# A change to a kernel

A Trainium2 kernel in Tile for eight cores. Each change is traced through the code before it is run; then its result is given, and at the end why.

## The inputs

From the reference program:

~~~python
D_MODEL = 2048
BATCH = 1
SEQ = 256
DEPTH = 2
GRID_W = 64
CTX_LEN = 256
N_MIXERS = 3
EXPAND = 2
D_BRANCH = EXPAND * D_MODEL
FNET_GROUPS = 16
FNET_GROUP_DIM = D_BRANCH // FNET_GROUPS
ATTN_HEAD_DIM = 64
ATTN_Q_HEADS = D_BRANCH // ATTN_HEAD_DIM
ATTN_KV_HEADS = 8
ATTN_GROUP = ATTN_Q_HEADS // ATTN_KV_HEADS
WINDOW = 128
ATTN_BLOCK = 128
ROPE_BASE = 10000.0
GMLP_CHUNK = 128
GMLP_GROUPS = 16
GMLP_GROUP_DIM = D_BRANCH // GMLP_GROUPS
EPS = 1e-6
NEG_INF = -1e30
kernel_name = 'hybrid_fnet_swa_gmlp_prefix_dit'
_drawn_inputs = setup_float32
def setup_float32(seed: int = 0) -> dict:
    key = jax.random.key(0)
    ks = jax.random.split(key, 18)
    n_of = [len(range(m, DEPTH, N_MIXERS)) for m in range(N_MIXERS)]
    kvw2 = 2 * ATTN_KV_HEADS * ATTN_HEAD_DIM
    def nrm(k, shape, s):
        return jax.random.normal(k, shape, jnp.float32) * s
    return {
        'x': nrm(ks[0], (BATCH, SEQ, D_MODEL), 1.0),
        'c': nrm(ks[1], (BATCH, D_MODEL), 1.0),
        'ctx': nrm(ks[2], (BATCH, CTX_LEN, D_MODEL), 1.0),
        'c_ctx': nrm(ks[3], (D_MODEL,), 1.0),
        'norm_g': 1.0 + nrm(ks[4], (DEPTH, D_MODEL), 0.02),
        'ada_w': nrm(ks[5], (DEPTH, D_MODEL, 3 * D_MODEL), 0.5 * D_MODEL ** -0.5),
        'ada_b': nrm(ks[6], (DEPTH, 3 * D_MODEL), 0.02),
        'w_out': nrm(ks[7], (DEPTH, D_BRANCH, D_MODEL), D_BRANCH ** -0.5),
        'fnet_w_in': nrm(ks[8], (n_of[0], D_MODEL, 2 * D_BRANCH), D_MODEL ** -0.5),
        'fnet_w_mix': nrm(ks[9], (n_of[0], FNET_GROUPS, FNET_GROUP_DIM, FNET_GROUP_DIM), FNET_GROUP_DIM ** -0.5),
        'attn_w_in': nrm(ks[10], (n_of[1], D_MODEL, 2 * D_BRANCH + kvw2), D_MODEL ** -0.5),
        'attn_sink': nrm(ks[11], (n_of[1], ATTN_Q_HEADS), 0.5),
        'gmlp_w_in': nrm(ks[12], (n_of[2], D_MODEL, 3 * D_BRANCH), D_MODEL ** -0.5),
        'gmlp_w_s': nrm(ks[13], (n_of[2], GMLP_GROUPS, GMLP_CHUNK, GMLP_CHUNK), GMLP_CHUNK ** -0.5),
        'gmlp_b_s': 1.0 + nrm(ks[14], (n_of[2], GMLP_GROUPS, GMLP_CHUNK), 0.02),
        'gmlp_ln_g': 1.0 + nrm(ks[15], (n_of[2], D_BRANCH), 0.02),
        'gmlp_ln_b': nrm(ks[16], (n_of[2], D_BRANCH), 0.02),
        'final_g': 1.0 + nrm(ks[17], (D_MODEL,), 0.02),
    }
def setup_float32(seed=0):
    import zlib
    import numpy as np
    out = dict(_drawn_inputs(seed))
    spreads = {}
    factors = {'ctx': 4.084, 'norm_g': 8.0, 'ada_b': 4.499, 'attn_sink': 8.0, 'final_g': 2.823}
    for name, (base, spread) in spreads.items():
        noise = np.random.default_rng([zlib.crc32(name.encode()), seed]).standard_normal(out[name].shape)
        drawn = base * np.exp(spread * noise) if base else spread * noise
        out[name] = __import__('jax').numpy.asarray(drawn.astype(out[name].dtype))
    for name, factor in factors.items():
        out[name] = (out[name] * factor).astype(out[name].dtype)
    return out
def setup_inputs():
    return {k: jnp.asarray(v).astype(jnp.bfloat16) for k, v in setup_float32(0).items()}
~~~

## The kernel

This version passes the check below. Parts that the changes do not touch are left out, as marked.

~~~python
import numpy as np
import ml_dtypes
import concourse.bass as bass
from concourse import mybir
BF = mybir.dt.bfloat16
HF = mybir.dt.float16
F32 = mybir.dt.float32
AF = mybir.ActivationFunctionType
OP = mybir.AluOpType
AXL = mybir.AxisListType
AX = ("core_a", "core_b", "hbm")
GROUPS = [list(range(8))]
EPS = 1e-6
D = 2048
# ... lines 15 to 56 left out
def kernel(tc, ins, outs):
    nc = tc.nc
    sync, act, dve, pe, pool = nc.sync, nc.scalar, nc.vector, nc.tensor, nc.gpsimd
    pid = sync.partition_id()
    ch_h, ch_b, ch_f = _consts()
    t_h = nc.inline_tensor(ch_h, name="const_h")
# ... lines 63 to 68 left out
    ):
        NB = {"A": 2, "B": 4, "W": 2}
        def psum(tag, shape=(128, 512), dt=F32):
            return ps.tile(list(shape), dt, tag=tag, name="ps" + tag, bufs=NB[tag])
        class Exchanges:
            def __init__(self, outs):
                self.block = tc.collective(replica_groups=GROUPS, shared_outs=[o[:] for o in outs], sems=len(outs))
                self.cc = self.block.__enter__()
                self.due = []
            def cast(self, out, in_, **kind):
                sem = self.cc.sems[len(self.due)]
                inc = self.cc.remote_dma_broadcast_einops(out, in_, remote_sem=sem, **kind)
                self.due.append((sem, inc, out))
                return self.cc.last_trigger
            def take(self, n):
                sem, inc, out = self.due[n]
                self.cc.wait_inc(sem, inc, acquire=[out])
            def close(self):
                self.block.__exit__(None, None, None)
        AG = "R p f -> S p R f"
        A2A = "R p S f -> S p R f"
        def after(d, o):
            tc.add_manual_dep(d.ins, o.ins.name, mybir.DependencyInfo(mybir.DependencyClass.Sync, mybir.DependencyReason.DATA),
                              reason="leaves the DMA queues to an exchange")
        gate = [None]
        depth = [0]
        big = []
        def load(out, in_, bulk=True):
            d = sync.dma_start(out=out, in_=in_)
            if gate[0] is not None:
                after(d, gate[0])
                gate[0] = None
            if bulk:
                if depth[0] and len(big) >= depth[0]:
                    after(d, big[-depth[0]])
                big.append(d)
            return d
# ... lines 106 to 111 stand in the diff
        cv = sb.tile([128, 2, 2], BF, name="cv")
        CH = sb.tile([128, ch_h.shape[1]], HF, name="CH")
        CB = sb.tile([128, ch_b.shape[1]], BF, name="CB")
        IDF = sb.tile([128, 128], F32, name="IDF")
        VR = sb.tile([48, 128], BF, name="VR")
        VR2 = sb.tile([10, 128], BF, name="VR2")
        ab, ng = ins["ada_b"], ins["norm_g"]
        with nc.allow_non_contiguous_dma(reason="512 elements"):
            act.dma_start(out=cv[:, :, 0], in_=ins["c"][0, :].rearrange("(k p) -> p k", p=128))
            act.dma_start(out=cv[:, :, 1], in_=ins["c_ctx"][:].rearrange("(k p) -> p k", p=128))
        act.dma_start(out=CH[:, 0:128], in_=t_h[:, 0:128])
# ... lines 123 to 125 left out
        CS = CH[:, 128:1152].rearrange("p (m f) -> p m f", m=2)
        IDH = CH[:, 0:128]
        ROT = CH[:, 1152:1280]
        COS, SIN = CH[:, 1280:1536], CH[:, 1536:1792]
        COSQ, SINQ = CH[:, 1792:2048], CH[:, 2048:2304]
        SELM, SELS = CH[:, 2304:2432], CH[:, 2432:2560]
        IDB, ONEB = CB[:, 0:128], CB[:, 128:256]
        MASK = CB[:, 256:1280].rearrange("p (b f) -> p b f", b=2)
        ada = ins["ada_w"]
        def load_ada(layer, c0):
            t = sb.tile([128, 2, 1024], BF, tag="ada", name="ada", bufs=6)
            load(t[:], ada[layer, :, c0 : c0 + 1024].rearrange("(k p) f -> p k f", p=128))
            return t
        own = [ab[0:1, bass.ds(pid * 256 + 4096, 256)]]
# ... lines 140 to 152 stand in the diff
        XJ = sb.tile([64, 2, D], HF, tag="hT1", name="XJ")
        XN, junk = XJ[:, 0], XJ[:, 1].bitcast(BF)
        act.activation(junk[:, 0:1024], X[:, 0:1024], AF.Square, accum_out=ss[:, 0:1])
        mh = sb.tile([128, 1], F32, name="mh")
        dve.memset(mh[:], -0.5)
        dve.tensor_tensor_reduce(out=junk[:, 1024:], in0=X[:, 1024:], in1=X[:, 1024:], scale=1.0, scalar=0.0,
                                 op0=OP.mult, op1=OP.add, accum_out=ss[:, 1:2])
        rx = sb.tile([64, 1], F32, name="rx")
        dve.tensor_tensor(out=rx[:], in0=ss[:, 0:1], in1=ss[:, 1:2], op=OP.add)
        dve.tensor_scalar(out=rx[:], in0=rx[:], scalar1=1.0 / D, scalar2=EPS, op0=OP.mult, op1=OP.add)
        pool.tensor_tensor(out=rx[:], in0=rx[:], in1=mh[0:64], op=OP.pow)
        xnT = sb.tile([128, 2, 16, 32], HF, tag="s2a", name="xnT")
        XT = [sb.tile([128, 2, 8, 8, 32], HF, tag="w16b", name="XT", bufs=2) for s in range(2)]
        for hf in range(2):
            dve.tensor_scalar(out=XN[:, hf * 1024 : hf * 1024 + 1024], in0=X[:, hf * 1024 : hf * 1024 + 1024],
                              scalar1=rx[:], scalar2=None, op0=OP.mult)
        pts = []
        for hf in range(2):
            pt = psum("B", (128, 8, 64), HF)
            for k in range(8):
# ... lines 173 to 184 stand in the diff
                    pe.matmul(out[:, j, :], tiles[:, k, (t0 + j) * 128 : (t0 + j) * 128 + 128], sv[:, k, :],
# ... lines 186 to 229 stand in the diff
                    next(fill, None)
                for t in range(2):
                    pe.matmul(pu[t][:], hT[s][:, k, t * 128 : t * 128 + 128], WU[:, k, :], start=(k == 0), stop=(k == 15))
        U = [sb.tile([128, 2, 512], HF, tag="U", name="U") for s in range(2)]
        PQ = [sb.tile([128, 2, 2, 2, 256], HF, tag="q8", name="PQ", bufs=2) for s in range(2)]
        SZ = [sb.tile([128, 4, 256], HF, tag="SZ", name="SZ") for s in range(2)]
        Y = [sb.tile([128, 4, 256], HF, tag="Y", name="Y") for s in range(2)]
        def u_ev(s, pu):
            act.copy(U[s][:, 0], pu[0][:])
            (act.copy if s else dve.tensor_copy)(U[s][:, 1], pu[1][:])
        def z_pair(s, zp):
            pz = psum("A", (128, 2, 256))
            for i in range(2):
                zt = zp * 2 + i
                for k in range(16):
                    pe.matmul(pz[:, i], WZ[:, k, zt * 128 : zt * 128 + 128], hT[s][:, k, :], start=(k == 0), stop=(k == 15))
            act.activation(SZ[s][:, zp * 2 : zp * 2 + 2], pz[:], AF.Silu)
        def dft(s):
            for g in range(2):
                for ct in range(2):
                    pp = psum("B")
                    for m in range(2):
                        c0 = g * 256 + ct * 128
                        pe.matmul(pp[:], U[s][:, m, c0 : c0 + 128], CS[:, m], start=(m == 0), stop=(m == 1))
                    act.copy(PQ[s][:, g, ct].rearrange("p i n -> p (i n)"), pp[:])
        def mix(s):
            for g in range(2):
                pf = psum("B", (128, 2, 256))
                for dt in range(2):
                    n = 0
                    for ct in range(2):
                        for i in range(2):
                            c0 = g * 256 + dt * 128
                            pe.matmul(pf[:, dt], M4[:, ct, i, c0 : c0 + 128], PQ[s][:, g, ct, i], start=(n == 0), stop=(n == 3))
                            n += 1
                dve.tensor_tensor(out=Y[s][:, 2 * g : 2 * g + 2], in0=pf[:], in1=SZ[s][:, 2 * g : 2 * g + 2], op=OP.mult)
        M4 = sb.tile([128, 2, 2, 512], HF, name="M4")
        def fold():
            for ct in range(2):
                for i in range(2):
                    pm = psum("B")
                    for k in range(2):
                        pe.matmul(pm[:], CS[:, k, i * 256 + ct * 128 : i * 256 + ct * 128 + 128],
                                  WM[:, k].rearrange("p g d -> p (g d)"), start=(k == 0), stop=(k == 1))
                    act.activation(M4[:, ct, i], pm[:], AF.Copy, scale=1.0 if i == 0 else -1.0)
        xT = sb.tile([128, 2, 512], F32, name="xT")
        def resid():
            for m in range(2):
                px = psum("B", (128, 512), BF)
                for t in range(4):
                    pe.transpose(px[:, t * 128 : t * 128 + 128], XO[:, t, m * 128 : m * 128 + 128], IDB)
                act.copy(xT[:, m], px[:])
        def w_out0(s, m, fill=None):
            if True:
                for r2 in range(4):
                    pp = psum("AB"[r2 % 2], (128, 2, 256))
                    for rr in range(2):
                        c0 = (r2 * 2 + rr) * 256 + m * 128
                        for k in range(4):
                            if fill is not None and k % 2 == 0:
                                next(fill, None)
# ... lines 291 to 343 stand in the diff
        ada_g0 = [load_ada(0, 4096), load_ada(0, 5120)]
        ada_s1 = [load_ada(1, 0), load_ada(1, 1024)]
        ada_c1 = [load_ada(1, 2048), load_ada(1, 3072)]
        WKV = sb.tile([128, 16, 128], BF, name="WKV")
        WQ = sb.tile([128, 16, 512], BF, name="WQ")
        with nc.allow_non_contiguous_dma(reason="64 columns"):
            load_cols(WKV[:, :, 0:64], w_at, 0, 16, pid * 64 + 4096)
            load_cols(WKV[:, :, 64:128], w_at, 0, 16, pid * 64 + 4608)
        for k in range(0, 16, 4):
            load_cols(WQ, w_at, k, k + 4, pid * 512)
        load(CB[:, 256:], t_b[:, 256:], False)
        load(IDF[:], t_f[:], False)
        FGB = sb.tile([128, 256], BF, name="FGB")
        load(FGB[:], ins["final_g"][:].unsqueeze(0).to_broadcast([128, 256]), False)
        SK = sb.tile([128, 8], BF, name="SK")
        load(SK[:], ins["attn_sink"][0:1, :].to_broadcast([128, 8]), False)
        x1T = sb.tile([128, 2, 512], F32, name="x1T")
        H1 = [sb.tile([128, 8, 2, 256], HF, tag="hT%d" % s, name="H1") for s in range(2)]
        epsc = sb.tile([128, 1], F32, name="epsc")
        dve.memset(epsc[:], EPS)
        ones8 = sb.tile([128, 128], F32, name="ones8")
        dve.memset(ones8[:], 1.0)
        mo = sb.tile([128, 3, 2, 2], F32, name="mo")
        sqs = [None, None]
        sq8 = [sb.tile([128, 8, 2], F32, name="sq8") for s in range(2)]
        def ada_fill(out, tiles, step):
            n = 0
            for i, ts in enumerate(tiles):
                for hf in range(2):
                    for j in range(8):
                        for k in range(2):
                            pe.matmul(out[:, i * 16 + hf * 8 + j, :], ts[hf][:, k, j * 128 : j * 128 + 128], sv[:, k, :],
                                      start=(k == 0), stop=(k == 1))
                        n += 1
                        if n % step == 0:
                            yield
        def modulation(pa, part):
            dve.tensor_copy(part[:].rearrange("p s (i f) -> p s i f", i=3),
                            pa[:].rearrange("p (i s t) v -> p s i (t v)", i=3, s=8))
        def modulation2(got):
            dve.tensor_reduce(out=mo[:].rearrange("p i t v -> p (i t v)"), in_=got[:].rearrange("p r f -> p f r"),
                              axis=AXL.X, op=OP.add)
            vb = VT[:, 48:54].rearrange("p (i t) -> p i t", i=3).unsqueeze(3).to_broadcast([128, 3, 2, 2])
            dve.tensor_tensor(out=mo[:], in0=mo[:], in1=vb, op=OP.add)
            vg = VT[:, 56:58].unsqueeze(2).to_broadcast([128, 2, 2])
            dve.scalar_tensor_tensor(out=mo[:, 2], in0=mo[:, 2], scalar=1.0, in1=vg, op0=OP.add, op1=OP.mult)
        def reduce_x1(s, m):
# ... lines 391 to 393 left out
            if True:
                p = pr[s][m]
                t4 = sb.tile([128, 4, 256], HF, tag="t4", name="t4")
                dve.tensor_tensor(out=t4[:], in0=p[:, 0:4], in1=p[:, 4:8], op=OP.add)
                t2 = sb.tile([128, 2, 256], HF, tag="w1", name="t2", bufs=7)
                dve.tensor_tensor(out=t2[:], in0=t4[:, 0:2], in1=t4[:, 2:4], op=OP.add)
                t1 = sb.tile([128, 256], F32, tag="w1", name="t1", bufs=7)
                dve.tensor_tensor(out=t1[:], in0=t2[:, 0], in1=t2[:, 1], op=OP.add)
                xo = x1T[:, m, s * 256 : s * 256 + 256]
                dve.scalar_tensor_tensor(out=xo, in0=t1[:], scalar=mo[:, 0, m, s : s + 1],
                                         in1=xT[:, m, s * 256 : s * 256 + 256], op0=OP.mult, op1=OP.add)
                sq = sb.tile([128, 256], BF, tag="sq", name="sq", bufs=2)
                act.activation(sq[:], xo, AF.Square)
                out.append(sq)
        def sumsq(s):
            psq = psum("W", (128, 2))
            for t in range(2):
# ... lines 411 to 417 stand in the diff
            dve.tensor_reduce(out=rs[:], in_=sq8[s][:].rearrange("p r t -> p t r"), axis=AXL.X, op=OP.add)
            dve.tensor_scalar(out=rs[:], in0=rs[:], scalar1=1.0 / D, scalar2=EPS, op0=OP.mult, op1=OP.add)
            pool.tensor_tensor(out=rs[:], in0=rs[:], in1=mh[:].to_broadcast([128, 2]), op=OP.pow)
            dg = sb.tile([128, 2, 128], F32, tag="w1", name="dg", bufs=7)
            for t in range(2):
                dve.tensor_scalar(out=dg[:, t], in0=IDF[:], scalar1=rs[:, t : t + 1], scalar2=None, op0=OP.mult)
            return dg
        def norm_h2(s, dg):
            rinv = psum("W", (128, 256))
            pe.matmul(rinv[:], ones8[:], dg[:].rearrange("p t q -> p (t q)"), start=True, stop=True)
            h1 = sb.tile([128, 2, 256], HF, tag="w1", name="h1", bufs=7)
            for m in range(2):
                t = sb.tile([128, 256], F32, tag="w1", name="h1t", bufs=7)
                dve.scalar_tensor_tensor(out=t[:], in0=x1T[:, m, s * 256 : s * 256 + 256], scalar=mo[:, 2, m, s : s + 1],
                                         in1=rinv[:], op0=OP.mult, op1=OP.mult)
                dve.tensor_scalar(out=h1[:, m], in0=t[:], scalar1=mo[:, 1, m, s : s + 1], scalar2=None, op0=OP.add)
            ex.cast(H1[s][:].rearrange("p r m n -> p r (m n)"), h1[:].rearrange("p m n -> p (m n)"), repeat=AG)
        po = [[sb.tile([128, 8, 256], HF, tag="pp", name="po", bufs=4) for m in range(2)] for s in range(2)]
        pr = [[sb.tile([128, 8, 256], HF, tag="pr", name="pr", bufs=2) for m in range(2)] for s in range(2)]
        got = sb.tile([128, 8, 12], F32, name="agot1")
        part = sb.tile([128, 8, 12], F32, name="apart1")
        ex = Exchanges([pr[0][0], pr[0][1], got, sq8[0], H1[0]])
        pa = psum("W", (128, 48, 2))
# ... lines 441 to 445 left out
        pu = [psum("B"), psum("B")]
        for k in range(8):
            for _ in range(3):
                next(fill, None)
            u_mm(1, pu, k, k + 1, fill)
        for _ in fill:
            pass
        modulation(pa, part)
        ex.cast(got[:], part[:], rearrange=A2A)
        for n in range(3):
            ex.take(n)
        u_mm(1, pu, 8, 16)
        modulation2(got)
        reduce_x1(0, 0)
        reduce_x1(0, 1)
        u_ev(1, pu)
        WZ1 = sb.tile([128, 16, 512], BF, tag="w16a", name="WZ1")
        for k in range(0, 16, 4):
# ... lines 464 to 472 stand in the diff
        ex.take(4)
        ex.close()
        mix(1)
        WO1 = sb.tile([128, 32, 256], BF, tag="w16c", name="WO1")
        for k in range(0, 32, 8):
            load(WO1[:, k : k + 8], ins["w_out"][1, k * 128 : k * 128 + 1024, bass.ds(pid * 256, 256)].rearrange("(k p) f -> p k f", p=128))
        gotg = sb.tile([128, 8, 4], F32, name="gotg")
        partg = sb.tile([128, 8, 4], F32, name="partg")
        ex = Exchanges([pr[1][0], pr[1][1], gotg, sq8[1], H1[1]])
        pa = psum("W", (128, 16, 2))
        fill = ada_fill(pa, (ada_g1,), 1)
        w_out0(1, 0)
        ex.cast(pr[1][0][:], po[1][0][:], rearrange=A2A)
        w_out0(1, 1, fill)
        ex.cast(pr[1][1][:], po[1][1][:], rearrange=A2A)
        for _ in fill:
            pass
        dve.tensor_copy(partg[:].rearrange("p s f -> p (s f)"), pa[:].rearrange("p j v -> p (j v)"))
# ... lines 491 to 496 stand in the diff
        QR = sb.tile([128, 4, 256], HF, tag="s2b", name="QR")
        SZ1 = sb.tile([128, 4, 256], F32, tag="ada", name="SZ1", bufs=6)
        def rope(dst, src, cos, sin):
            pr_ = psum("W", (128, 256))
            pe.matmul(pr_[:], ROT, src, start=True, stop=True)
            ta = sb.tile([128, 256], HF, tag="w1", name="ropa", bufs=7)
            tb = sb.tile([128, 256], F32, tag="w1", name="ropb", bufs=7)
            dve.tensor_tensor(out=ta[:], in0=src, in1=cos, op=OP.mult)
            dve.tensor_tensor(out=tb[:], in0=pr_[:], in1=sin, op=OP.mult)
            dve.tensor_tensor(out=dst, in0=ta[:], in1=tb[:], op=OP.add)
        kb = sb.tile([128, 256], HF, name="kb")
        def kv(s):
            pk = psum("B", (128, 256))
            for k in range(16):
                pe.matmul(pk[:], WKV[:, k, :], H1[s][:, k // 2, k % 2, :], start=(k == 0), stop=(k == 15))
# ... lines 512 to 525 stand in the diff
            for k in range(16):
                if fill is not None:
                    next(fill, None)
                pe.matmul(pq[:], WQ[:, k, p * 128 : p * 128 + 128], H1[0][:, k // 2, k % 2, :], start=(k == 0), stop=(k == 15))
            qb = sb.tile([128, 256], HF, tag="qb", name="qb", bufs=2)
            act.copy(qb[:], pq[:])
            qbs[p] = qb
        def q_rope(p):
            rope(QR[:, p], qbs[p][:], COSQ, SINQ)
        pzs = [None] * 4
        def z1_mm(p, k0=0, k1=16):
            if k0 == 0:
                pzs[p] = psum("A", (128, 256))
            pz = pzs[p]
            for k in range(k0, k1):
                pe.matmul(pz[:], WZ1[:, k, p * 128 : p * 128 + 128], H1[0][:, k // 2, k % 2, :], start=(k == 0), stop=(k == 15))
            if k1 < 16:
                return
            act.activation(SZ1[:, p], pz[:], AF.Silu)
# ... lines 545 to 551 stand in the diff
                              axis=AXL.X, op=OP.add)
            dve.tensor_tensor(out=g1[:], in0=g1[:], in1=VT[:, 54:56].unsqueeze(2).to_broadcast([128, 2, 2]), op=OP.add)
# ... lines 554 to 562 stand in the diff
                for t in range(2):
                    pe.transpose(px[:, t, m * 128 : m * 128 + 128], x1T[:, m, t * 128 : t * 128 + 128], IDF[:])
            act.copy(X1N[:], px[:])
        NM = sb.tile([128, 4, 2, 128], BF, name="NM")
        pool.memset(NM[:], 0.0)
        MT = sb.tile([128, 4, 256], BF, tag="s2a", name="MT")
# ... lines 569 to 588 stand in the diff
            for b in range(2):
                for e in range(2):
                    rows = slice(64 * e, 64 * e + 64)
                    pe.matmul(pscs[e][:, b], QR[rows, p, b * 128 : b * 128 + 128], KT[rows, 256:512], start=True, stop=True)
            for e in range(2):
                dve.tensor_reduce(out=mc[:, :, e], in_=pscs[e][:], axis=AXL.X, op=OP.max)
            dve.scalar_tensor_tensor(out=NM[:, p].rearrange("p b (e r) -> p b e r", e=2)[:, :, :, 0], in0=mc[:], scalar=-1.0,
                                     in1=NX[:, p], op0=OP.mult, op1=OP.min)
            dve.tensor_tensor(out=ES[:, p], in0=NM[:, p].rearrange("p b (e r) -> p b e r", e=2)[:, :, :, 0],
                              in1=SKF[:, 2 * p : 2 * p + 2].unsqueeze(1).to_broadcast([128, 2, 2]), op=OP.add)
        def maxima2(p):
            pm = psum("W", (128, 2, 128), BF)
            for b in range(2):
                pe.transpose(pm[:, b], NM[:, p, b], IDB)
            act.copy(MT[:, p], pm[:].rearrange("p b q -> p (b q)"))
            act.activation(ES[:, p], ES[:, p], AF.Exp)
        Y1 = sb.tile([128, 4, 256], HF, name="Y1")
        YG = [sb.tile([128, 8, 256], HF, tag="pp", name="YG", bufs=4) for p in range(4)]
        PTs = [None] * 4
        def scores(p):
            PT = sb.tile([128, 2, 4, 256], HF, tag="q8", name="PT", bufs=2)
            PTs[p] = PT
            for kp in range(2):
                pst = [psum("B", (128, 2, 256)) for _ in range(2)]
                for e in range(2):
                    rows = slice(64 * e, 64 * e + 64)
                    pe.matmul(pst[e][:], SELM[rows, :], MT[rows, p].unsqueeze(1).to_broadcast([64, 2, 256]), start=True, stop=False)
                for t in range(2):
                    kt = kp * 2 + t
                    for e in range(2):
                        rows = slice(64 * e, 64 * e + 64)
# ... lines 620 to 626 left out
        def values(p):
# ... lines 628 to 635 left out
            for kt in range(4):
                for e in range(2):
                    rows = slice(64 * e, 64 * e + 64)
# ... lines 639 to 644 left out
            dg = sb.tile([128, 4, 128], HF, tag="dgr", name="dgr", bufs=2)
            dve.tensor_tensor(out=dg[:], in0=IDH.unsqueeze(1).to_broadcast([128, 4, 128]),
                              in1=rd[:].unsqueeze(2).to_broadcast([128, 4, 128]), op=OP.mult)
            num = sb.tile([128, 256], F32, tag="w1", name="num", bufs=7)
            dve.tensor_tensor(out=num[:], in0=pov[:], in1=SZ1[:, p], op=OP.mult)
            return dg, num
        def scaled(p, dg, num):
            prb = psum("A", (128, 256))
            for b in range(2):
                for e in range(2):
                    pe.matmul(prb[64 * e : 64 * e + 64, b * 128 : b * 128 + 128], ONEB[:, 0:64], dg[:, b * 2 + e], start=True, stop=True)
            dve.tensor_tensor(out=Y1[:, p], in0=num[:], in1=prb[:], op=OP.mult)
            ex.cast(YG[p][:], Y1[:, p], repeat=AG)
        pw = []
        def w_out1(p):
            if not pw:
                pw.extend([psum("W", (128, 256)), psum("W", (128, 256))])
            for t in range(2):
                for r in range(8):
                    pe.matmul(pw[t][:], YG[p][:, r, t * 128 : t * 128 + 128], WO1[:, r * 4 + p, :],
                              start=(p == 0 and r == 0), stop=(p == 3 and r == 7))
        kv(0)
        q_mm(0)
# ... lines 668 to 702 stand in the diff
        v_nat(1)
        c_max(1)
        maxima2(0)
        scores(0)
        c_max(2)
        maxima2(1)
        scores(1)
        v = values(0)
# ... lines 711 to 718 left out
        v = values(2)
        ex.take(0)
        w_out1(0)
        scaled(2, *v)
        v = values(3)
        ex.take(1)
        w_out1(1)
        scaled(3, *v)
# ... lines 727 to 748 stand in the diff
~~~

## The check

Each version is built for the chip and then run in the instruction-level simulator with its race detector on. The run must end, and the outputs must be finite and agree with the reference within bounds. A version can fail by a data race, a semaphore race, a deadlock, NaN or inf, wrong values, a read of memory that it has not written, or a refusal by the build. The simulator fills memory that was never written with NaN and refuses most reads of bytes that still belong to an earlier tile. Tile gives a tile its slot at its first write; tiles of one tag take their slots in the order in which the code first writes them, while other ready work may be reordered; a deadlock over slots is found when the kernel is built.

## Change 1, to the kernel above

~~~diff
--- before.py
+++ after.py
@@ -106,6 +106,8 @@
         warm = sb.tile([128, 2], F32, name="warm")
         dve.memset(warm[:], 0.0)
         act.activation(warm[:, 0:1], warm[:, 1:2], AF.Silu)
+        zt = sb.tile([128, 512], HF, tag="U", name="zt")
+        pool.memset(zt[:], 0.0)
         X = sb.tile([64, D], BF, tag="hT0", name="X")
         load(X[0:32, :], ins["x"][0, bass.ds(pid * 32, 32), :])
         load(X[32:64, :], ins["ctx"][0, bass.ds(pid * 32, 32), :])
@@ -140,13 +142,12 @@
         own += [ab[1:2, bass.ds(pid * 256 + j * 2048, 256)] for j in range(3)]
         own += [ng[1:2, bass.ds(pid * 256, 256)]]
         w_in, w_at = ins["fnet_w_in"], ins["attn_w_in"]
-        adaA = [load_ada(0, 0), load_ada(0, 2048)]
+        adaA = [load_ada(0, c0) for c0 in (0, 1024, 2048, 3072)]
         WU = sb.tile([128, 16, 512], BF, tag="w16a", name="WU")
         WZ = sb.tile([128, 16, 512], BF, tag="w16c", name="WZ")
         def load_cols(dst, w, k0, k1, col):
             n = dst.shape[2]
             load(dst[:, k0:k1, :], w[0, k0 * 128 : k1 * 128, bass.ds(col, n)].rearrange("(k p) f -> p k f", p=128))
-        load_cols(WU, w_in, 0, 4, pid * 512)
         sv = sb.tile([128, 2, 2], HF, name="sv")
         act.activation(sv[:], cv[:], AF.Silu)
         ss = sb.tile([64, 2], F32, name="ss")
@@ -173,12 +174,35 @@
                 pe.transpose(pt[:, k], XN[:, hf * 1024 + k * 128 : hf * 1024 + k * 128 + 128], IDH[0:64, 0:64])
             pts.append(pt)
             (act.copy, dve.tensor_copy)[hf](xnT[:, 0, hf * 8 : hf * 8 + 8], pt[:, :, 0:32])
-        agot = [sb.tile([128, 8, 32], F32, name="agot%d" % i) for i in range(2)]
-        ex = Exchanges([XT[0], XT[0], XT[1], XT[1], agot[0], agot[1]])
+        agot = sb.tile([128, 8, 64], F32, name="agot")
+        ex = Exchanges([XT[0], XT[0], XT[1], XT[1], agot])
         def send_xt(s, hf):
             return ex.cast(XT[s][:, hf].rearrange("p r k t -> p r (k t)"),
                            xnT[:, s, hf * 8 : hf * 8 + 8].rearrange("p k t -> p (k t)"), repeat=AG)
         send_xt(0, 0)
+        gate[0] = send_xt(0, 1)
+        for k in range(0, 12, 4):
+            load_cols(WU, w_in, k, k + 4, pid * 512)
+        load_cols(WU, w_in, 12, 14, pid * 512)
+        load_cols(WU, w_in, 14, 16, pid * 512)
+        def load_z(zp):
+            for k in range(0, 16, 8):
+                load(WZ[:, k : k + 8, zp * 256 : zp * 256 + 256],
+                     w_in[0, k * 128 : k * 128 + 1024, bass.ds(pid * 512 + 4096 + zp * 256, 256)].rearrange("(k p) f -> p k f", p=128))
+        depth[0] = 4
+        load_z(0)
+        load(CH[:, 128:1152], t_h[:, 128:1152], False)
+        WM = sb.tile([128, 2, 2, 256], BF, name="WM")
+        for g in range(2):
+            load(WM[:, :, g, :], ins["fnet_w_mix"][0, g].rearrange("(t p) d -> p t d", p=128), False)
+        load_z(1)
+        load(CH[:, 1152:], t_h[:, 1152:], False)
+        depth[0] = 3
+        for j, src in enumerate(own):
+            load(VR2[2 * j : 2 * j + 2, :], src.rearrange("o (r f) -> (o r) f", f=128), False)
+        XO = sb.tile([128, 4, 256], BF, tag="s2b", name="XO")
+        load(XO[:, 0:2, :], ins["x"][0, :, bass.ds(pid * 256, 256)].rearrange("(t p) f -> p t f", p=128), False)
+        load(XO[:, 2:4, :], ins["ctx"][0, :, bass.ds(pid * 256, 256)].rearrange("(t p) f -> p t f", p=128), False)
         def ada_mm(out, tiles, t0, nt):
             for j in range(nt):
                 for k in range(2):
@@ -186,44 +210,38 @@
                               start=(k == 0), stop=(k == 1))
         VT = sb.tile([128, 58], F32, name="VT")
         hT = [sb.tile([128, 16, 256], HF, tag="hT%d" % s, name="hT") for s in range(2)]
-        md = [None, None]
-        adagot = [None, None]
-        def ada_first(hf, tiles):
-            pa = psum("W", (128, 2, 8, 2))
-            for i in range(2):
-                ada_mm(pa[:, i], tiles[i], 0, 8)
-            part = sb.tile([128, 32], F32, tag="apart", name="apart", bufs=2)
-            dve.tensor_copy(part[:], pa[:].rearrange("p i j v -> p (i j v)"))
-            adagot[hf] = agot[hf]
-            return ex.cast(agot[hf][:], part[:], repeat=AG)
-        def ada_mod(hf):
-            m = sb.tile([128, 2, 8, 2], F32, tag="amod", name="amod", bufs=2)
-            md[hf] = m
-            dve.tensor_reduce(out=m[:].rearrange("p i j v -> p (i j v)"), in_=adagot[hf][:].rearrange("p r f -> p f r"),
+        md = sb.tile([128, 2, 16, 2], F32, name="md")
+        def ada_mod():
+            dve.tensor_reduce(out=md[:].rearrange("p i j v -> p (i j v)"), in_=agot[:].rearrange("p r f -> p f r"),
                               axis=AXL.X, op=OP.add)
-            vs = VT[:, hf * 8 : hf * 8 + 8].unsqueeze(2).to_broadcast([128, 8, 2])
-            vc = VT[:, 16 + hf * 8 : 24 + hf * 8].unsqueeze(2).to_broadcast([128, 8, 2])
-            vg = VT[:, 32 + hf * 8 : 40 + hf * 8].unsqueeze(2).to_broadcast([128, 8, 2])
-            dve.tensor_tensor(out=m[:, 0], in0=m[:, 0], in1=vs, op=OP.add)
-            dve.tensor_tensor(out=m[:, 1], in0=m[:, 1], in1=vc, op=OP.add)
-            dve.scalar_tensor_tensor(out=m[:, 1], in0=m[:, 1], scalar=1.0, in1=vg, op0=OP.add, op1=OP.mult)
+            vs = VT[:, 0:16].unsqueeze(2).to_broadcast([128, 16, 2])
+            vc = VT[:, 16:32].unsqueeze(2).to_broadcast([128, 16, 2])
+            vg = VT[:, 32:48].unsqueeze(2).to_broadcast([128, 16, 2])
+            dve.tensor_tensor(out=md[:, 0], in0=md[:, 0], in1=vs, op=OP.add)
+            dve.tensor_tensor(out=md[:, 1], in0=md[:, 1], in1=vc, op=OP.add)
+            dve.scalar_tensor_tensor(out=md[:, 1], in0=md[:, 1], scalar=1.0, in1=vg, op0=OP.add, op1=OP.mult)
         def make_h(s, hf):
             for kk in range(8):
                 o = hT[s][:, hf * 8 + kk, :].rearrange("p (r t) -> p r t", r=8)
-                dve.tensor_scalar(out=o, in0=XT[s][:, hf, :, kk, :], scalar1=md[hf][:, 1, kk, s : s + 1],
-                                  scalar2=md[hf][:, 0, kk, s : s + 1], op0=OP.mult, op1=OP.add)
-        ev = ada_first(0, adaA)
+                dve.tensor_scalar(out=o, in0=XT[s][:, hf, :, kk, :], scalar1=md[:, 1, hf * 8 + kk, s : s + 1],
+                                  scalar2=md[:, 0, hf * 8 + kk, s : s + 1], op0=OP.mult, op1=OP.add)
         vt_ps = psum("W", (128, 48), BF)
         pe.transpose(vt_ps[:], VR[:], IDB[0:48, 0:48])
         act.copy(VT[:, 0:48], vt_ps[:])
-        gate[0] = ev
-        send_xt(0, 1)
-        ex.take(0)
-        ex.take(1)
-        adaB = [load_ada(0, 1024), load_ada(0, 3072)]
-        load_cols(WU, w_in, 4, 8, pid * 512)
-        ada_mod(0)
+        pa = psum("W", (128, 4, 8, 2))
+        for i in range(4):
+            ada_mm(pa[:, i], adaA[i], 0, 8)
+        part = sb.tile([128, 64], F32, name="apart")
+        dve.tensor_copy(part[:], pa[:].rearrange("p i j v -> p (i j v)"))
+        ex.cast(agot[:], part[:], repeat=AG)
+        for n in range(3):
+            ex.take(n)
+        pd = psum("A")
+        for _ in range(9):
+            pe.matmul(pd[:], zt[:, 0:128], zt[:], start=True, stop=True)
+        ada_mod()
         make_h(0, 0)
+        make_h(0, 1)
         def u_mm(s, pu, k0, k1, fill=None):
             for k in range(k0, k1):
                 if fill is not None:
@@ -291,53 +309,25 @@
                             pe.matmul(pp[:, rr], WO0[k // 2][:, k % 2, c0 : c0 + 128], Y[s][:, k], start=(k == 0), stop=(k == 3))
                     (dve.tensor_copy if r2 % 2 else act.copy)(po[s][m][:, r2 * 2 : r2 * 2 + 2], pp[:])
         pu = [psum("B"), psum("B")]
-        u_mm(0, pu, 0, 4)
-        ev = ada_first(1, adaB)
-        ex.take(2)
-        ex.take(3)
-        gate[0] = ev
-        load_cols(WU, w_in, 8, 12, pid * 512)
-        load_cols(WU, w_in, 12, 14, pid * 512)
-        load_cols(WU, w_in, 14, 16, pid * 512)
-        def load_z(zp):
-            for k in range(0, 16, 8):
-                load(WZ[:, k : k + 8, zp * 256 : zp * 256 + 256],
-                     w_in[0, k * 128 : k * 128 + 1024, bass.ds(pid * 512 + 4096 + zp * 256, 256)].rearrange("(k p) f -> p k f", p=128))
-        load_z(0)
-        load(CH[:, 128:1152], t_h[:, 128:1152], False)
-        WM = sb.tile([128, 2, 2, 256], BF, name="WM")
-        for g in range(2):
-            load(WM[:, :, g, :], ins["fnet_w_mix"][0, g].rearrange("(t p) d -> p t d", p=128), False)
-        load_z(1)
-        load(CH[:, 1152:], t_h[:, 1152:], False)
-        depth[0] = 3
-        for j, src in enumerate(own):
-            load(VR2[2 * j : 2 * j + 2, :], src.rearrange("o (r f) -> (o r) f", f=128), False)
-        XO = sb.tile([128, 4, 256], BF, tag="s2b", name="XO")
-        load(XO[:, 0:2, :], ins["x"][0, :, bass.ds(pid * 256, 256)].rearrange("(t p) f -> p t f", p=128), False)
-        load(XO[:, 2:4, :], ins["ctx"][0, :, bass.ds(pid * 256, 256)].rearrange("(t p) f -> p t f", p=128), False)
-        u_mm(0, pu, 4, 8)
-        ada_mod(1)
-        make_h(0, 1)
+        u_mm(0, pu, 0, 16)
         for hf in range(2):
             dve.tensor_copy(xnT[:, 1, hf * 8 : hf * 8 + 8], pts[hf][:, :, 32:64])
             send_xt(1, hf)
+        ex.take(3)
         ex.take(4)
-        ex.take(5)
         ex.close()
-        u_mm(0, pu, 8, 16)
         u_ev(0, pu)
         z_pair(0, 0)
         make_h(1, 0)
         dft(0)
         fold()
         make_h(1, 1)
+        z_pair(0, 1)
+        mix(0)
+        resid()
         v2_ps = psum("W", (128, 10), BF)
         pe.transpose(v2_ps[:], VR2[:], IDB[0:10, 0:10])
         act.copy(VT[:, 48:58], v2_ps[:])
-        z_pair(0, 1)
-        mix(0)
-        resid()
         WO0 = [sb.tile([128, 2, D], BF, tag="w16b", name="WO0", bufs=2) for _ in range(2)]
         for k in range(4):
             load(WO0[k // 2][:, k % 2], ins["w_out"][0, bass.ds(pid * 512 + k * 128, 128), :])
@@ -411,7 +401,7 @@
                 for m in range(2):
                     pe.matmul(psq[:, t : t + 1], sqs[s][m][:, t * 128 : t * 128 + 128], ONEB[:, 0:1], start=(m == 0), stop=(m == 1))
             sq1 = sb.tile([128, 2], F32, tag="sq1", name="sq1", bufs=2)
-            dve.tensor_copy(sq1[:], psq[:])
+            act.copy(sq1[:], psq[:])
             ex.cast(sq8[s][:], sq1[:], repeat=AG)
         def norm_h1(s):
             rs = sb.tile([128, 2], F32, tag="rs", name="rs", bufs=2)
@@ -464,9 +454,9 @@
             load_cols(WZ1, w_at, k, k + 4, pid * 512 + 5120)
         ada_g1 = [load_ada(1, 4096), load_ada(1, 5120)]
         z_pair(1, 0)
+        dft(1)
         sumsq(0)
         ex.take(3)
-        dft(1)
         dg = norm_h1(0)
         z_pair(1, 1)
         norm_h2(0, dg)
@@ -491,6 +481,8 @@
         ex.cast(gotg[:], partg[:], rearrange=A2A)
         SKF = sb.tile([128, 8], F32, name="SKF")
         dve.tensor_copy(SKF[:], SK[:])
+        NSK = sb.tile([128, 8], F32, name="NSK")
+        dve.tensor_scalar(out=NSK[:], in0=SK[:], scalar1=-1.0, scalar2=None, op0=OP.mult)
         KT = sb.tile([128, 512], HF, name="KT")
         VTT = sb.tile([128, 512], HF, name="VTT")
         VA = sb.tile([128, 4, 64], HF, name="VA")
@@ -512,14 +504,14 @@
             n0 = s * 256
             dst = kb[:] if s == 0 else KT[:, n0 : n0 + 256]
             act.copy(dst[0:64], pk[0:64, :])
-            dve.tensor_copy(dst[64:128], pk[0:64, :])
+            act.copy(dst[64:128], pk[0:64, :])
             act.copy(VTT[64:128, n0 : n0 + 256], pk[64:128, :])
         def v_nat(s):
             n0 = s * 256
             pv = psum("W", (128, 2, 64), HF)
             for t in range(2):
                 pe.transpose(pv[:, t], VTT[64:128, n0 + t * 128 : n0 + t * 128 + 128], IDH[64:128, 64:128])
-            dve.tensor_copy(VA[:, 2 * s : 2 * s + 2], pv[:])
+            act.copy(VA[:, 2 * s : 2 * s + 2], pv[:])
         qbs = [None] * 4
         def q_mm(p, fill=None):
             pq = psum("A", (128, 256))
@@ -545,7 +537,9 @@
             if p == 3:
                 act.activation(warm[:, 0:1], warm[:, 1:2], AF.Exp)
         GB = sb.tile([128, 256], F32, name="GB")
-        X1N = sb.tile([128, 2, 256], F32, name="X1N")
+        X1N = sb.tile([128, 2, 256], F32, tag="Y", name="X1N")
+        GBF = sb.tile([128, 256], F32, name="GBF")
+        X1F = sb.tile([128, 2, 256], F32, tag="SZ", name="X1F")
         def gate1b(gotg):
             g1 = sb.tile([128, 2, 2], F32, name="g1")
             dve.tensor_reduce(out=g1[:].rearrange("p t v -> p (t v)"), in_=gotg[:].rearrange("p r f -> p f r"),
@@ -554,9 +548,12 @@
             pg = psum("W", (128, 256))
             for m in range(2):
                 gw = sb.tile([128, 128], F32, tag="gw", name="gw", bufs=2)
-                dve.tensor_copy(gw[:], g1[:, m, 0:1].to_broadcast([128, 128]))
+                act.copy(gw[:], g1[:, m, 0:1].to_broadcast([128, 128]))
                 pe.matmul(pg[:, m * 128 : m * 128 + 128], gw[:], IDF[:], start=True, stop=True)
             act.copy(GB[:], pg[:])
+            dve.tensor_tensor(out=GBF[:], in0=GB[:], in1=FGB[:], op=OP.mult)
+            for t in range(2):
+                dve.tensor_tensor(out=X1F[:, t], in0=X1N[:, t], in1=FGB[:], op=OP.mult)
         def natural():
             px = psum("W", (128, 2, 256))
             for m in range(2):
@@ -569,20 +566,26 @@
         ES = sb.tile([128, 4, 2, 2], F32, name="ES")
         NX = sb.tile([128, 4, 2, 2], F32, name="NX")
         def x_max(p):
-            mx = sb.tile([128, 2, 2], F32, tag="mx", name="mx", bufs=2)
             pscs = [psum("B", (128, 2, 256)) for _ in range(2)]
             for b in range(2):
                 for e in range(2):
                     rows = slice(64 * e, 64 * e + 64)
-                    pe.matmul(pscs[e][:, b], QR[rows, p, b * 128 : b * 128 + 128], KT[rows, 0:256], start=True, stop=True)
+                    pe.matmul(pscs[e][:, b], QR[rows, p, b * 128 : b * 128 + 128], KT[rows, 0:256], start=True, stop=False)
+                for e in range(2):
+                    pe.matmul(pscs[e][:, b, 128 - 128 * b : 256 - 128 * b], IDB, MASK[:, b, 128 - 128 * b : 256 - 128 * b],
+                              start=False, stop=True)
+            sc = sb.tile([128, 2, 2, 256], BF, tag="pr", name="sc", bufs=2)
             for e in range(2):
-                psc = pscs[e]
-                for b in range(2):
-                    jk = sb.tile([128, 256], BF, tag="jk", name="jk", bufs=2)
-                    dve.tensor_tensor_reduce(out=jk[:], in0=psc[:, b], in1=MASK[:, b, 0:256], scale=1.0,
-                                             scalar=SKF[:, 2 * p + e : 2 * p + e + 1], op0=OP.add, op1=OP.max,
-                                             accum_out=mx[:, b, e : e + 1])
-            dve.tensor_scalar(out=NX[:, p], in0=mx[:], scalar1=-1.0, scalar2=None, op0=OP.mult)
+                act.copy(sc[:, e], pscs[e][:])
+            m1 = sb.tile([128, 2, 2, 128], BF, tag="t4", name="m1")
+            dve.tensor_tensor(out=m1[:], in0=sc[:, :, :, 0:128], in1=sc[:, :, :, 128:256], op=OP.max)
+            m2 = sb.tile([128, 2, 2, 64], BF, tag="m2", name="m2", bufs=1)
+            dve.tensor_tensor(out=m2[:], in0=m1[:, :, :, 0:64], in1=m1[:, :, :, 64:128], op=OP.max)
+            mx = sb.tile([128, 2, 2], F32, tag="mx", name="mx", bufs=2)
+            dve.tensor_reduce(out=mx[:], in_=m2[:], axis=AXL.X, op=OP.max)
+            dve.scalar_tensor_tensor(out=NX[:, p], in0=mx[:].rearrange("p e b -> p b e"), scalar=-1.0,
+                                     in1=NSK[:, 2 * p : 2 * p + 2].unsqueeze(1).to_broadcast([128, 2, 2]),
+                                     op0=OP.mult, op1=OP.min)
         def c_max(p):
             mc = sb.tile([128, 2, 2], F32, tag="mc", name="mc", bufs=2)
             pscs = [psum("B", (128, 2, 256)) for _ in range(2)]
@@ -668,35 +671,36 @@
         rope(KT[:, 0:256], kb[:], COS, SIN)
         v_nat(0)
         q_mm(1)
-        q_rope(0)
         ex.take(0)
         reduce_x1(1, 0)
+        q_rope(0)
         q_mm(2)
         ex.take(1)
         reduce_x1(1, 1)
-        ex.take(2)
-        natural()
         q_rope(1)
         q_mm(3)
+        sumsq(1)
+        ex.take(2)
+        ex.take(3)
         q_rope(2)
-        sumsq(1)
-        ex.take(3)
+        natural()
         z1_mm(0)
+        dg = norm_h1(1)
         q_rope(3)
-        dg = norm_h1(1)
         z1_mm(1)
         norm_h2(1, dg)
         x_max(0)
+        gate1b(gotg)
         x_max(1)
         z1_mm(2)
         x_max(2)
-        gate1b(gotg)
         z1_mm(3, 0, 8)
         x_max(3)
         ex.take(4)
         ex.close()
-        XF = [sb.tile([128, 8, 129], F32, tag="w16b", name="XF", bufs=2) for t in range(2)]
-        ex = Exchanges(YG + XF)
+        XF = [sb.tile([128, 8, 256], BF, tag="w16b", name="XF", bufs=2) for t in range(2)]
+        S8 = [sb.tile([128, 8, 1], F32, name="S8") for t in range(2)]
+        ex = Exchanges(YG + [XF[0], S8[0], XF[1], S8[1]])
         kv(1)
         z1_mm(3, 8, 16)
         c_max(0)
@@ -727,22 +731,30 @@
         for p in range(2, 4):
             ex.take(p)
             w_out1(p)
-        X2 = sb.tile([128, 2, 256], F32, name="X2")
-        XG = sb.tile([128, 2, 129], F32, name="XG")
+        XG = sb.tile([128, 2, 256], BF, name="XG")
+        s2 = sb.tile([128, 2], F32, name="s2")
         for t in range(2):
-            dve.tensor_tensor(out=X2[:, t], in0=pw[t][:], in1=GB[:], op=OP.mult)
-            dve.tensor_tensor(out=X2[:, t], in0=X2[:, t], in1=X1N[:, t], op=OP.add)
-            jq = sb.tile([128, 256], F32, tag="w1", name="jq", bufs=7)
-            act.activation(jq[:], X2[:, t], AF.Square, accum_out=XG[:, t, 128:129])
-            dve.tensor_tensor(out=XG[:, t, 0:128].bitcast(BF), in0=X2[:, t], in1=FGB[:], op=OP.mult)
+            tg = sb.tile([128, 256], F32, tag="w1", name="tg", bufs=7)
+            dve.tensor_tensor(out=tg[:], in0=pw[t][:], in1=GBF[:], op=OP.mult)
+            dve.tensor_tensor(out=XG[:, t], in0=tg[:], in1=X1F[:, t], op=OP.add)
             ex.cast(XF[t][:], XG[:, t], repeat=AG)
+            X2 = sb.tile([128, 256], F32, tag="w1", name="X2", bufs=7)
+            dve.tensor_tensor(out=X2[:], in0=pw[t][:], in1=GB[:], op=OP.mult)
+            dve.tensor_tensor(out=X2[:], in0=X2[:], in1=X1N[:, t], op=OP.add)
+            act.activation(X2[:], X2[:], AF.Square, accum_out=s2[:, t : t + 1])
+            ex.cast(S8[t][:], s2[:, t : t + 1], repeat=AG)
+        st = sb.tile([128, 2], F32, name="st")
         for t in range(2):
-            ex.take(4 + t)
-            st = sb.tile([128, 1], F32, tag="st", name="st", bufs=2)
-            dve.tensor_reduce(out=st[:], in_=XF[t][:, :, 128:129].rearrange("p r o -> p o r"), axis=AXL.X, op=OP.add)
-            dve.tensor_scalar(out=st[:], in0=st[:], scalar1=1.0 / D, scalar2=EPS, op0=OP.mult, op1=OP.add)
-            pool.tensor_tensor(out=st[:], in0=st[:], in1=mh[:], op=OP.pow)
+            ex.take(5 + 2 * t)
+            dve.tensor_reduce(out=st[:, t : t + 1], in_=S8[t][:].rearrange("p r o -> p o r"), axis=AXL.X, op=OP.add)
+            dve.tensor_scalar(out=st[:, t : t + 1], in0=st[:, t : t + 1], scalar1=1.0 / D, scalar2=EPS, op0=OP.mult, op1=OP.add)
+            pool.tensor_tensor(out=st[:, t : t + 1], in0=st[:, t : t + 1], in1=mh[:], op=OP.pow)
+        ex.take(4)
+        ex.take(6)
+        ex.close()
+        for t in range(2):
             XOUT = sb.tile([128, 8, 256], BF, tag="pr", name="XOUT", bufs=2)
-            dve.tensor_scalar(out=XOUT[:], in0=XF[t][:].bitcast(BF)[:, :, 0:256], scalar1=st[:], scalar2=None, op0=OP.mult)
-            sync.dma_start(out=outs[0][0, t * 128 : t * 128 + 128, :], in_=XOUT[:].rearrange("p r f -> p (r f)"))
-        ex.close()
+            for h in range(2):
+                dve.tensor_scalar(out=XOUT[:, h * 4 : h * 4 + 4], in0=XF[t][:, h * 4 : h * 4 + 4], scalar1=st[:, t : t + 1], scalar2=None, op0=OP.mult)
+                sync.dma_start(out=outs[0][0, t * 128 : t * 128 + 128, h * 1024 : h * 1024 + 1024],
+                               in_=XOUT[:, h * 4 : h * 4 + 4].rearrange("p r f -> p (r f)"))
~~~

### Trace

1. The hunks, in order.
- A new `zt` [128,512] HF in tag `U`, written by `pool.memset`.
- `adaA` becomes four `ada` tiles (tag of 6). The first `WU` load leaves this place.
- One `agot` [128,8,64]; the first exchange has 5 outs. The `WU`, `WZ`, `WM`, `VR2` and `XO` loads and those of `CH` from column 128 on now stand behind `gate[0] = send_xt(0, 1)`, with `depth` 4 and then 3.
- One `md` [128,2,16,2], one `pa` (128,4,8,2) in tag W, takes 0 to 2, and nine dummy matmuls into `pd` (tag A).
- `u_mm(0, pu, 0, 16)` in one piece, takes 3 and 4; `v2_ps` moves after `resid`.
- `sumsq`, `kv`, `v_nat`, `gw`: copies move from DVE to ACT. `dft(1)` moves before `sumsq(0)`.
- New `NSK`, `GBF`, `X1F` (tag `SZ`); `X1N` goes into tag `Y`.
- `x_max`: the mask is added by matmul; `sc` is in tag `pr`, `m1` in tag `t4`, `m2` is new.
- The order of the second layer's first part changes.
- The final exchange has 8 outs: `YG`, `XF` (BF), `S8`. The last norm and the output are rewritten.

2. First exchange, semaphores. `cast` takes `self.cc.sems[len(self.due)]`. The casts in code order are `send_xt(0,0)` on 0, `send_xt(0,1)` on 1, `agot` on 2, then `send_xt(1,0)` and `send_xt(1,1)` on 3 and 4. The outs list has 5 members, so 5 semaphores exist. `for n in range(3): ex.take(n)` waits for both halves of `XT[0]` and for `agot`, and takes 3 and 4 come after both sends for s=1. Every reader is covered: `ada_mod` by take 2, `make_h(0,*)` by 0 and 1, `make_h(1,*)` by 3 and 4.

3. Can the gate close a circle? The first `WU` load waits for the trigger of `send_xt(0,1)`. That send needs `xnT[:,0,8:16]`, hence `pts[1]`, `XN`, `X` and `IDH`. `X` is loaded before the gate, `CH[:,0:128]` by `act.dma_start`. The cast of `agot` needs `sv` and `adaA`, whose four loads stand before the gate. `big` holds 2+4+5=11 entries when `depth` becomes 4, so `big[-4]` is a `WU` load, always an earlier transfer. No arrow points forward.

4. Does the merged modulation keep its index order? The tiles begin at columns 0, 1024, 2048, 3072, so `pa` flat is shift low, shift high, scale low, scale high, 16 values each. `md` flat is i*32 + j*2 + v: i=0, j=8 gives 16, the start of shift high; i=1, j=0 gives 32, scale low. `agot` rows are 64 long, reduced over r. The biases `VT[:, 0:16]`, `16:32`, `32:48` are the two old halves joined. `make_h` reads `hf * 8 + kk`, up to 15. Each accumulation in `pa` starts at k=0 and ends at k=1 before the next start, so a cleared bit belongs to a finished sum. The values agree.

5. Slots of the early part. `ada`: 4+2 fill six slots, and the next two need `adaA` released by `ada_mm`, which needs none of them. B: `pts` 2 and `pu` 2 fill four banks; `dft(0)` next needs `pts[0]`, read by the `xnT[:,1]` copies before it in code, and those need nothing later. A: `pd` takes one of two, with only matmuls as accessors. W: `vt_ps`, `pa`, both drained. `zt` in tag `U` is memset whole before the nine matmuls and last read by them; `U[0]` is first written later. `zt` is zeros and `pd` is never read.

6. Moved copies. `act.copy(dst[64:128], pk[0:64, :])` reads PSUM partitions 0 to 63 and writes SBUF 64 to 127; ScalarE may read PSUM and write SBUF. The Trainium skill's PSUM page gives ScalarE that access, and no term there ties output partitions to input partitions. `act.copy(gw[:], g1[:, m, 0:1].to_broadcast(...))` is an SBUF read with step 0. `act.copy(sq1[:], psq[:])` reads finished sums. `dft(1)` needs `U[1]`, written by `u_ev(1)` earlier.

7. The second layer's order. `qb` has 2 slots: `q_mm(2)` needs `q_rope(0)`, now just before it; `q_mm(3)` needs `q_rope(1)`, also before it. Casts in the exchange: `pr[1][0]` 0, `pr[1][1]` 1, `gotg` 2, `sumsq(1)` 3, `norm_h2(1)` 4. `sumsq(1)` now stands before takes 2 and 3, so every core sends before it waits. `gate1b` follows take 2. In `w1` (7 slots) `dg` lives through two rope tiles; even counted together with the three tiles of `norm_h2`, they are six in all.

8. `natural()` precedes `gate1b`, so `X1N` is written before `X1F` reads it, and `GB` before `GBF`. `X1N` is 2048 bytes in tag `Y`, as is `Y`; `Y[1]` was last read by `w_out0(1,1)`, before it in code. `X1F` follows `SZ[1]`, last read by `mix(1)`. `natural` reads only columns 0 to 255 of `x1T`, finished in `reduce_x1(0,*)`.

9. `x_max` in PSUM. For b=0: scores for e=0 and e=1 with start=True into two banks, then for each e the mask into columns 128:256, start=False. The columns' bits were just set, so the mask adds. b=1 starts again and clears the bits of the bank; b=0 is then complete and its data stay, since only bits are cleared. Columns without a mask matmul are complete after one write; on hardware their missing stop changes nothing, as the PSUM page says `last_mm` has no observable effect there. A check that tracks unstopped groups cannot be judged from the lines.

10. Row tiles: the scores use rows 0:64 and 64:128, each e in its own bank, so the two different row tiles never write one bank. The mask matmul uses all 128 rows and follows the score write to its bank in the PE queue, where the skill's TensorE page has matmuls start and complete in program order. The overlap rule quoted for row tiles is for two of one tiling mode.

11. Is an unmasked quarter wrong? The constants' lines are left out. With window 128, the diagonal blocks (b=0 keys 0:128, b=1 keys 128:256) lie within distance 127, so a symmetric mask is zero there. The maximum is also only a shift: `NM` feeds both `MT` and `ES`, so its bf16 rounding cancels. `mx` is (e,b), turned by `"p e b -> p b e"`; `NSK` is broadcast over b. min(-max, -sink) equals the old seeded maximum negated.

12. `sc` in tag `pr` (2 slots) while the exchange that has `pr[1][*]` as outs is still open. Could a peer still write there? Each `pr[1][m]` receives one cast, and takes 0 and 1 with `acquire=[out]` precede `reduce_x1(1,*)`, whose reads precede the slot's release. If the block's exit also counted as a use, `sc` would wait for `ex.close()`, which needs take 4, from `norm_h2(1)`; that chain needs no `sc`. B would hold `pscs` of `x_max(0)` and `x_max(1)` meanwhile, and the chain to take 4 needs A and W only. It closes without a circle, though the exit's inner workings are not printed.

13. `m1`, `m2`, `mx`: 256→128→64→1, all written in full; maximum is not an accumulating sum, and `mx` is F32. Space: `m2` 512, `GBF` 1024 and small tiles are added, against `jk` 1024, `X1N` 2048 and `X2` 2048 removed. SBUF shrinks.

14. Final exchange. Casts: `YG` 0 to 3, `XF[0]` 4, `S8[0]` 5, `XF[1]` 6, `S8[1]` 7; 8 outs. Takes 5 and 7 precede the sums, 4 and 6 the scaling. `XG = pw*GBF + X1F` equals (pw*GB + X1N)*g. `s2` column 0 is sent while column 1 is written, disjoint bytes. `XF` is 4096 bytes in the 8192-byte slots of `w16b`. `XOUT` halves h cover ranks 4h to 4h+3, columns 1024h, all 2048. `pw[t]` is read twice by DVE, with no later PE write.

15. Weighing. No certain fault was met. The riskiest new access is `sc` in the slots of `pr` during the open exchange, closed by the takes 0 and 1 with acquire ahead of `reduce_x1(1,*)`; second is the partly stopped group in `x_max`, closed by the written-bits rule. A slot deadlock from the first or a refusal over the second remains the residual risk. The forecast is a pass.

Verdict before the run: it passes the check (chance of passing: 77 in 100).

### Result

The version deadlocked.

~~~text
concourse.bass_interp.DeadlockException: Deadlock detected!
Tile S8_1444 (needed by I-1445, InstRemoteDMABroadcastHostgenTriggerAnt from kernel.py::76) is waiting for a slot of tag 'S8' (without tag= or offset=, a tile's tag is its name) of pool 'sb' (bufs=1); all of that tag's slots are held by S8_1443.
If the tiles on a line above must be live at the same time, raise bufs= for their tag or give some of them another tag.
Core 0, ins I-1446, InstRegisterAlu from kernel.py::76 deadlocked waiting for instruction I-1445, InstRemoteDMABroadcastHostgenTriggerAnt from kernel.py::76 to start in instruction I-1446
Core 0, ins I-1630, InstRemoteDMABroadcastHostgenTriggerAnt from kernel.py::80 deadlocked waiting for instruction I-1445, InstRemoteDMABroadcastHostgenTriggerAnt from kernel.py::76 to complete in instruction I-1630
Core 0, ins I-1630, InstRemoteDMABroadcastHostgenTriggerAnt from kernel.py::80 deadlocked waiting for instruction I-1446, InstRegisterAlu from kernel.py::76 to start in instruction I-1630
Core 0, ins I-1701, InstRemoteDMABroadcastHostgenTriggerAnt from kernel.py::80 deadlocked waiting for instruction I-1630, InstRemoteDMABroadcastHostgenTriggerAnt from kernel.py::80 to start in instruction I-1701
Core 0, ins I-1761, InstRemoteWaitInc from kernel.py::85 deadlocked waiting for instruction I-1630, InstRemoteDMABroadcastHostgenTriggerAnt from kernel.py::80 to complete in instruction I-1761
Core 0, ins I-1761, InstRemoteWaitInc from kernel.py::85 deadlocked waiting for instruction I-1445, InstRemoteDMABroadcastHostgenTriggerAnt from kernel.py::76 to start in instruction I-1761
Core 0, ins I-1761, InstRemoteWaitInc from kernel.py::85 deadlocked waiting for instruction I-1701, InstRemoteDMABroadcastHostgenTriggerAnt from kernel.py::80 to start in instruction I-1761
Core 0, ins I-1764, InstMatmult from kernel.py::667 deadloc
~~~

## Trying a fix

The message says that tile `S8_1444`, needed by I-1445 (trigger, kernel.py::76), waits for tag 'S8' of pool 'sb', bufs=1, whose only slot `S8_1443` holds. The change brought `S8 = [sb.tile([128, 8, 1], F32, name="S8") for t in range(2)]`: neither tile has a tag or `bufs=`, so both share one slot. Both stand in the outs of the final `Exchanges`, so both must have slots when it opens. `S8[0]` is released only after its sum, behind `ex.take(5)`, whose count needs a later cast of that exchange. I-1446, I-1630, I-1701 and I-1761 wait behind I-1445; the text is cut at I-1764. The repair must supply two slots: `bufs=2`. `XF` has two already; `sq8` puts one tile in each exchange, and no other new printed list repeats the slip.

~~~diff
--- before.py
+++ after.py
@@ -700,5 +700,5 @@
         ex.close()
         XF = [sb.tile([128, 8, 256], BF, tag="w16b", name="XF", bufs=2) for t in range(2)]
-        S8 = [sb.tile([128, 8, 1], F32, name="S8") for t in range(2)]
+        S8 = [sb.tile([128, 8, 1], F32, name="S8", bufs=2) for t in range(2)]
         ex = Exchanges(YG + [XF[0], S8[0], XF[1], S8[1]])
         kv(1)
~~~

With two slots the opening of the final exchange waits for no tile that its own takes must release. The second slot holds 32 bytes of data per partition before padding, far less than the removed `X2` and `jk` gave back. The deadlock may have hidden a second fault: the partly stopped groups in `x_max`, `sc` in the slots of `pr` before the close, or the four-byte rows of the `S8` cast. None shows a certain fault, so a pass is likely. Chance of passing: 84 in 100.

The patched version passed the check.

The pass confirms that the shared slot was the fault: `bufs=2` alone lets the final exchange open and the kernel finish with values in bounds. Neither `sc` in the slots of `pr` nor the partly stopped groups in `x_max` made this check fail, though no run tested either alone. The patch cures the fault, was not run on a chip, and takes back no part of the change. No other printed place needs mending.

## Why change 1 failed

The deciding rule comes from the message and Tile: tiles of one tag share its `bufs` slots, and a slot is free only after every accessor of the tile in it. Before the change the final exchange was `Exchanges(YG + XF)`, with `bufs=4` on tag `pp` and `bufs=2` on `w16b`; the sums travelled in column 128 of `XF`, so no two outs of that exchange relied on the default of one slot.

On a chip. The build stops while the instructions are being ordered, so no program exists and nothing reaches a chip.

The trace in hindsight. Step 14 went wrong. It counted "8 outs" and checked the sums and the takes, but never compared the number of outs of each tag with the number of its slots. The neighbouring `XF` line carries `tag="w16b"` and `bufs=2`; the `S8` line carries neither. The kernel already gives tiles that must coexist separate tags or names, as in `tag="hT%d" % s` and the removed `name="agot%d" % i`, and gives `po` and `pr` explicit `bufs`. Steps 5, 7, 8 and 12 looked at slots, but none at those of `S8`.

Steps 2 and 7 treat a take as a wait. `wait_inc` by default only declares a count; this core's later accesses to the acquired buffer wait for it.

Step 10 limits the row-tile rule to one tiling mode. The PSUM page limits only its measurement so; the vendor's sentence there is general. The doubts of steps 9 and 12, unstopped columns and `sc` in tag `pr`, stand unchanged in the patched version, which passed.

To carry over. When several tiles passed to one collective share a tag, given or by default their name, check that the tag has a slot for each. The collective's opening needs all of them at once, and in a pool with `bufs=1` a tag without its own `bufs=` has only one slot.
